# A change to a kernel

A Trainium2 kernel in raw Bass. Each change is traced through the code before it is run; then its result is given, and at the end why.

## The inputs

From the reference program:

~~~python
D_MODEL = 1024
BATCH = 1
SEQ = 512
DEPTH = 2
CHUNK = 64
Q_BLOCK = 128
EPS = 1e-6
MLA_HEADS = 6
MLA_Q_RANK = 256
MLA_KV_RANK = 128
MLA_NOPE = 64
MLA_ROPE = 32
MLA_V = 64
ROPE_THETA = 10000.0
DIFF_HEADS = 6
DIFF_QK = 32
DIFF_V = 2 * DIFF_QK
CH_HEADS = 4
CH_HD = 64
CH_LEFT = 8
CH_BAND = (CH_LEFT + 1) * CHUNK
REL_MAX = 256
N_REL = REL_MAX + CHUNK
MLA_WIDTH = MLA_HEADS * MLA_V
DIFF_WIDTH = DIFF_HEADS * DIFF_V
CH_WIDTH = CH_HEADS * CH_HD
MIX_WIDTH = MLA_WIDTH + DIFF_WIDTH + CH_WIDTH
IN_MLA = MLA_Q_RANK + MLA_KV_RANK + MLA_ROPE
IN_DIFF = 2 * DIFF_HEADS * 2 * DIFF_QK + DIFF_HEADS * DIFF_V
IN_CH = 3 * CH_WIDTH
IN_WIDTH = IN_MLA + IN_DIFF + IN_CH
D_FF = 2816
CONV_W = 3
DEPTH_2 = 1
N_HEADS_ATTN = 8
HEAD_DIM = 64
D_ATTN = N_HEADS_ATTN * HEAD_DIM
D_SSM = D_MODEL // 2
SSM_GROUP = 16
N_SSM_GROUPS = D_SSM // SSM_GROUP
SSM_STATE = 64
DT_MIN = 1e-3
DT_MAX = 1e-1
N_EXPERT_GROUPS = 4
EXPERTS_PER_GROUP = 8
TOP_K = 2
D_EXPERT = D_MODEL // 4
def setup_inputs(seed=0):
    out = dict(first_inputs(seed))
    for name, value in second_inputs(seed + 1).items():
        if name != "x":
            out[name + "_2"] = value
    return out
def setup_inputs(seed=0):
    import zlib
    import numpy as np
    out = dict(_drawn_inputs(seed))
    spreads = {}
    factors = {'mla_q_norm': 3.001,
     'mla_kv_norm': 2.957,
     'diff_norm': 3.172,
     'mla_out_norm': 2.887,
     'chunk_out_norm': 4.49,
     'norm_mix_g_2': 2.827,
     'q_norm_g_2': 7.855,
     'k_norm_g_2': 5.667,
     'ssm_A_re_2': 64.0,
     'ssm_B_im_2': 2.765,
     'ssm_C_re_2': 2.673,
     'b_router_group_2': 29.057,
     'b_router_expert_2': 8.0,
     'ssm_C_im_2': 2.835,
     'norm_ffn_g_2': 3.905}
    for name, (base, spread) in spreads.items():
        noise = np.random.default_rng([zlib.crc32(name.encode()), seed]).standard_normal(out[name].shape)
        drawn = base * np.exp(spread * noise) if base else spread * noise
        out[name] = __import__('jax').numpy.asarray(drawn.astype(out[name].dtype))
    for name, factor in factors.items():
        out[name] = (out[name] * factor).astype(out[name].dtype)
    return out
~~~

## The kernel

This version passes the check below. Parts that the changes do not touch are left out, as marked.

~~~python
import math
from contextlib import ExitStack
import concourse.bass as bass
from concourse import mybir
F32 = mybir.dt.float32
F32R = mybir.dt.float32r
I32 = mybir.dt.int32
ALU = mybir.AluOpType
ACT = mybir.ActivationFunctionType
AX_X = mybir.AxisListType.X
P = 128
T = 512
D = 1024
KD = D // P
NQ = T // P
LAYERS = 2
EPS = 1e-6
Q_RANK, KV_RANK, NOPE, ROPE, MLA_H, MLA_V = 256, 128, 64, 32, 6, 64
# ... lines 19 to 21 left out
JF = D_FF // P
MLA_SCALE = (NOPE + ROPE) ** -0.5
DIFF_SCALE = DIFF_QK ** -0.5
CH_SCALE = CH_HD ** -0.5
MASKED = -1e30
VCOLS = DIFF_H * DIFF_V + CH_H * CH_HD
SLOT = 2 * KD * P
RING = 3
FEATURE_BLOCKS = 7
TOKEN_BLOCKS = 3
BLOCKS_PROJ = FEATURE_BLOCKS + TOKEN_BLOCKS
BLOCKS_MLA = 2
BLOCKS_OUT = 4
BLOCKS_FFN_IN = JF
BLOCKS_FFN_OUT = 2 * KD
BLOCK_MLA = BLOCKS_PROJ
BLOCK_OUT = BLOCK_MLA + BLOCKS_MLA
BLOCK_FFN_IN = BLOCK_OUT + BLOCKS_OUT
BLOCK_FFN_OUT = BLOCK_FFN_IN + BLOCKS_FFN_IN
LAYER_BLOCKS = BLOCK_FFN_OUT + BLOCKS_FFN_OUT
assert LAYER_BLOCKS % RING == 0
BODY = 2 * RING
OUT_BUFFER = [n % 3 if n < BLOCKS_FFN_OUT - 2 else n % 2 for n in range(BLOCKS_FFN_OUT)]
ACTS_FIRST = 19
SPLIT_FFN = BLOCKS_PROJ + BLOCKS_OUT
SPLIT_OUT = SPLIT_FFN + JF
SPLITS = SPLIT_OUT + BLOCKS_FFN_OUT
H_HIGH_AT = 33
IN_WORK = H_HIGH_AT - JF - 6
# ... lines 51 to 61 left out
PAR_W = _at
# ... lines 63 to 100 left out
BETWEEN = {n - 1: ("token", n // NQ, n % NQ) for n in range(TOKEN_BLOCKS * NQ)}
BETWEEN.update({13 + 2 * n: name for n, name in enumerate(SMALL)})
assert 13 + 2 * SMALL.index(("uq", MLA_H - 1)) < FIRST_MLA - 4 and TOKEN_BLOCKS * NQ < 13
def attention_order():
    order = [BETWEEN[-1]]
    scored = 0
    for t in range(NPB + VALUE_LAG + NQ):
# ... lines 108 to 112 left out
        if 0 <= pair < PAIRS and kc < NQ:
            order.append(("heads", pair, kc))
        if LAG <= t < NPB + LAG:
            order.append(("turn", t - LAG))
# ... lines 117 to 137 stand in the diff
X_PARTS = 4
def squares_at(i, k, part=0):
    return SQUARES_AT[i] + ((2 * k + 1 - part) if i == FINAL else k) + 1
# ... lines 141 to 147 stand in the diff
    if n < BLOCK_MLA:
        return "token", n - FEATURE_BLOCKS, NQ - 1
    if n < BLOCK_OUT:
# ... lines 151 to 156 left out
def block_words(n):
    if n == FEATURE_BLOCKS + 2:
        return KD * P
    if n == BLOCK_MLA:
        return 2 * MLA_H * P
    if n == BLOCK_MLA + 1:
        return 2 * MLA_H * MLA_V
    if n >= BLOCK_FFN_OUT:
        return JF // 2 * P
    return SLOT
FH, FD = 8, 64
SSM = D // 2
SG, SC, SN = 32, 16, 64
# ... lines 170 to 221 left out
def attention2_order():
    order = []
# ... lines 224 to 280 left out
def fixed(p):
    return isinstance(p, int) and p < STEPS
# ... lines 283 to 290 stand in the diff
    with ExitStack() as ctx:
        def sb(name, shape, dt=F32):
            return ctx.enter_context(nc.sbuf_tensor(name, shape, dt))
        def sem(name):
            return ctx.enter_context(nc.semaphore(name))
        def second_names(*parts):
            with ExitStack() as place:
                return [place.enter_context(nc.sbuf_tensor(name, shape, dt)) for name, shape, dt in parts]
        x = sb("x", [P, KD, T])
        w_low, ring = [None] * RING, [None] * RING
# ... lines 301 to 304 left out
        par = sb("par", [P, PAR_W])
# ... lines 306 to 312 left out
        rstd = sb("rstd", [P, 2, T])
# ... lines 314 to 316 left out
        (h_low,) = second_names(("h_low", [P, KD, T], F32R))
        h = sb("h", [P, KD, T])
        (w_low[0],) = second_names(("w_low0", [P, SLOT], F32R))
        ring[0] = sb("ring0", [P, SLOT])
        (experts,) = second_names(("experts", [P, EXPERT_SLOTS * EXPERT_WORDS], F32))
        w_high = second_names(("before_w_high", [P, 6 * T], F32), *[(f"w_high{n}", [P, SLOT], F32R) for n in range(2)])[1:]
# ... lines 323 to 328 stand in the diff
        trig = extra[:, 4 * T:5 * T]
        pos_i = extra[:, 5 * T:6 * T].bitcast(I32)
        tmp = [extra[:, (2 + EXTRA_PROBS + n) * T:(3 + EXTRA_PROBS + n) * T] for n in range(4)]
        dist = extra[:, (6 + EXTRA_PROBS) * T:]
        h_high = second_names(("before_h_high", [P, H_HIGH_AT * T], F32), ("h_high", [P, KD, T], F32R))[1]
# ... lines 334 to 341 stand in the diff
        def part(words):
            used[0] += words
            assert used[0] <= 22 * 1024
            return work[:, used[0] - words:used[0]]
# ... lines 346 to 377 left out
        act_high += [rstd_high[:]] + [h_high[:, n, :] for n in range(JF - EARLY)]
        sum_tiles = [work[:, (JF + 1 + n) * T:(JF + 2 + n) * T] for n in range(5)]
        table_tmp = [work[:, (41 + n) * T:(42 + n) * T] for n in range(3)]
# ... lines 381 to 386 stand in the diff
            if i == FFN2:
                return late_square[:, 0:T], (late_square[:, T:2 * T], rstd[:, 0, :])
            if part:
                return rstd[:, 0, :], (sum_tiles[3], sum_tiles[4])
# ... lines 391 to 453 left out
        bank = [ctx.enter_context(nc.psum_tensor(f"bank{b}", [P, T], F32)) for b in range(8)]
        def c(name, n=None):
            lo, hi = CON[name]
            return con[:, lo:hi] if n is None else con[:, lo + n:lo + n + 1]
# ... lines 458 to 460 left out
        def g(name, n):
            lo = PAR[name][0]
            return par[:, lo + n:lo + n + 1]
        pe_done = sem("pe_done")
# ... lines 465 to 474 left out
        par_in = sem("par_in")
# ... lines 476 to 479 left out
        squares = sem("squares")
# ... lines 481 to 486 stand in the diff
        mla_rstd = sem("mla_rstd")
# ... lines 488 to 510 left out
        h_split = sem("h_split")
        w_rounded = sem("w_rounded")
        w_split = sem("w_split")
# ... lines 514 to 519 left out
        ffn_act = sem("ffn_act")
# ... lines 521 to 597 left out
        def _(sp):
# ... lines 599 to 604 left out
            def load(l, n, src):
                if n >= RING:
                    sp.wait_ge(pe_done, done(l, *last_use(n - RING)))
                else:
                    sp.wait_ge(pe_done, done(l, *last_use(n - RING + LAYER_BLOCKS)) - PER_LAYER)
                sp.dma_start(ring[n % RING][:, 0:block_words(n)], src).then_inc(arrived[n % RING], 16)
            for l in range(LAYERS):
                if l:
                    sp.wait_ge(ffn_act, l * JF)
                sp.dma_start(par[:], a["par"][l]).then_inc(par_in, 16)
                for n in range(RING):
                    load(l, n, a["w_feature"][l * FEATURE_BLOCKS + n])
                if l == 0:
                    sp.dma_start(con2[:], a["con2"]).then_inc(con2_in, 16)
                if l:
# ... lines 620 to 638 left out
                with sp.Fori(1, JF // RING) as r:
                    for s in range(RING):
                        sp.wait_ge(pe_done, r * (2 * RING) + (done(l, "ffn_in", s, 1) - 2 * RING))
                        slot = (BLOCK_FFN_IN + s) % RING
                        sp.dma_start(ring[slot][:], a["w_ffn_in"][l * JF + r * RING + s]).then_inc(arrived[slot], 16)
                for n in range(JF // RING * RING, JF):
                    load(l, BLOCK_FFN_IN + n, a["w_ffn_in"][l * JF + n])
                for n in range(BLOCKS_FFN_OUT):
                    load(l, BLOCK_FFN_OUT + n, a["w_ffn_out"][l * BLOCKS_FFN_OUT + n])
            def load2(n, src):
                if n >= RING:
                    sp.wait_ge(pe_done, done2(*last_use2(n - RING)))
                else:
                    sp.wait_ge(pe_done, done(LAYERS - 1, *last_use(n - RING + LAYER_BLOCKS)))
                sp.dma_start(ring[n % RING][:], src).then_inc(arrived[n % RING], 16)
            load2(B2_U, a["w2_in"][0])
            sp.wait_ge(pe_done, done(LAYERS - 1, *last_use(B2_S - RING + LAYER_BLOCKS)))
# ... lines 656 to 734 left out
        def _(pe):
            order = []
            def finish(ins, *name):
                order.append(name)
                return ins.then_inc(pe_done, 1)
            def weights(l, n):
                pe.wait_ge(arrived[n % RING], l * (LAYER_BLOCKS // RING * 16) + 16 * (n // RING + 1))
                return ring[n % RING]
            def keep_busy(dst, count):
                for _ in range(count):
                    pe.matmul(dst[:], c("ones"), con[:, 0:T], start=True, stop=True)
            def norm_sum(i, dst, *name, part=0, idle=None):
                acc, pair = square_tiles(i, part)
                pe.wait_ge(summed, sums_at(i, KD - 2, part))
                pe.matmul(dst[:], c("ones"), acc, start=True, stop=False)
                if idle is not None:
                    keep_busy(idle, 1)
                pe.wait_ge(squares, squares_at(i, KD - 1, part))
                finish(pe.matmul(dst[:], c("ones"), pair[(KD - 1) % 2], start=False, stop=True), *name)
# ... lines 754 to 767 stand in the diff
                    pe.matmul(dst, high[:, at], h_low[:, k, :], start=False, stop=False)
                    return pe.matmul(dst, low[:, at], h_high[:, k, :], start=False, stop=p == KD - 1)
                def first_two(i, n0, slot, names, b0=0):
                    pe.wait_ge(w_split, l * SPLITS + (n0 + 1))
                    for p, k in enumerate(TILE_ORDER[i]):
                        pe.wait_ge(h_split, l * (3 * KD) + (i * KD + p + 1))
                        for s in range(2):
# ... lines 775 to 807 stand in the diff
                for k in range(2):
                    ins = pe.matmul(bank[4][:], c("ones"), sq3[:, k, :], start=k == 0, stop=k == 1)
                finish(ins, "sum_q", 0)
                pe.wait_ge(mla_squares, l * 3 + 3)
                pe.wait_ge(feature_out, l * 14 + 12)
                finish(pe.matmul(bank[3][:], c("ones"), sq3[:, 2, :], start=True, stop=True), "sum_kv", 0)
                def token_tile(b, tc):
# ... lines 815 to 818 left out
                    if tc == 0:
                        pe.wait_ge(w_split, l * SPLITS + (n + 1))
# ... lines 821 to 915 left out
                for b in range(1, BLOCKS_OUT):
                    pe.wait_ge(w_split, l * SPLITS + (BLOCKS_PROJ + b + 1))
                    for s in range(2):
                        m = 2 * b + s
                        pe.wait_ge(x_added, l * (2 * KD) + (m - 1))
                        for k in range(KD):
# ... lines 922 to 929 stand in the diff
                    for s in range(2):
# ... lines 931 to 946 stand in the diff
                for j in range(BODY, JF // BODY * BODY):
                    order.extend([("ffn_in", j, 0), ("ffn_in", j, 1)])
                for j in range(JF // BODY * BODY, JF):
                    ffn_in((BLOCK_FFN_IN + j) % RING, j, j, l * (2 * JF) + (2 * j - 3))
                def ffn_out(m, lo, hi):
                    n = 2 * m + lo // (JF // 2)
                    high, low = w_high[OUT_BUFFER[n]], w_low[(BLOCK_FFN_OUT + n) % RING]
                    dst = bank[4 + m % 2][:]
                    pe.wait_ge(w_split, l * SPLITS + (SPLIT_OUT + n + 1))
# ... lines 956 to 971 left out
                for m in range(2, KD):
# ... lines 973 to 979 stand in the diff
            keep_busy(bank[2], 1)
# ... lines 981 to 987 left out
            pe.wait_ge(w_split, U_SPLIT)
            for k in range(KD):
                pe.wait_ge(h_split, H2_SPLITS + k + 1)
# ... lines 991 to 994 left out
            def mid_tile(i):
                name, n = MID_TILES[i][0], B2_MID + i // 2
                high, low = mid_high[i // 2 % 2], w_low[n % RING]
# ... lines 998 to 1292 left out
        def _(pool):
# ... lines 1294 to 1425 left out
        def _(act):
            def root(i):
                act.activation(rstd[:, 0, :], bank[7][:], ACT.Ln, scale=1.0 / D, bias=c("eps")).then_inc(logs, 1)
                act.wait_ge(logs, i + 1)
                act.activation(rstd[:, 1, :], rstd[:, 0, :], ACT.Exp, scale=-0.5).then_inc(rstd_ready, 1)
            def square(i, k, part=0):
# ... lines 1432 to 1434 left out
                act.activation(pair[k % 2] if k else acc, x[:, k, :], ACT.Square, scale=joint_gains[:, k:k + 1] if part else 1.0)\
                   .then_inc(squares, 1)
            act.preload_act_table_set("natural_log_exp_and_others")
# ... lines 1438 to 1455 stand in the diff
                if l == 0:
                    act.wait_ge(con2_in, 16)
                    act.activation(s5[:, 15, :], c2("log_dt"), ACT.Exp).then_inc(s5_act, 1)
                for t in range(14):
                    if l == 0 and t == 3:
# ... lines 1461 to 1464 left out
                        act.wait_ge(trig_angle, 12)
# ... lines 1466 to 1471 stand in the diff
                        act.wait_ge(roped, l * (MLA_H + 2) + 1)
                        act.activation(stat[:, 0, 0:1], c("eps"), ACT.Copy).then_inc(feature_out, 1)
                        act.wait_ge(feature_out, l * 14 + 3)
                        for k in range(3):
                            act.activation(sq3[:, k, :], cqkv[:, k, :], ACT.Square).then_inc(mla_squares, 1)
                    else:
                        scale = 1.0 if 7 <= t < 10 or t >= 12 else (c("diff_q", t - 4) if t < 7 else CH_SCALE)
                        dst = {4: 0, 5: 1, 6: 2, 7: 3, 8: 4, 9: 5, 10: 6, 11: 7, 12: 8, 13: 9}[t]
                        act.activation(qk[:, dst, :], bank[t % 4][:], ACT.Copy, scale=scale).then_inc(feature_out, 1)
                    if t % 2 and t < 13:
                        round_weights((t + 3) // 2, (t + 3) // 2 % 2)
                def mla_roots():
                    act.wait_ge(pe_done, done(l, "sum_q", 0))
                    act.activation(tmp[2][:], bank[4][:], ACT.Ln, scale=1.0 / Q_RANK, bias=c("eps")).then_inc(mla_logs, 1)
                    act.wait_ge(pe_done, done(l, "sum_kv", 0))
                    act.activation(tmp[3][:], bank[3][:], ACT.Ln, scale=1.0 / KV_RANK, bias=c("eps")).then_inc(mla_logs, 1)
                    act.wait_ge(mla_logs, l * 2 + 2)
                    act.activation(tmp[2][:], tmp[2][:], ACT.Exp, scale=-0.5).then_inc(mla_rstd, 1)
# ... lines 1490 to 1510 left out
                for u, (kind, hd, m, i) in enumerate(MAPS):
# ... lines 1512 to 1514 left out
                    act.activation(probs[u % PBUF][:, 0:nk], probs[u % PBUF][:, 0:nk], ACT.Exp, bias=stat[:, 0, u:u + 1],
                                   scale=-1.0, accum_out=rsum[:, u:u + 1]).then_inc(exped, 1)
# ... lines 1517 to 1536 left out
                for n, k in enumerate(TILE_OF_PAIR):
# ... lines 1538 to 1540 left out
                    act.activation(osq[:, k, :], h[:, k, :], ACT.Square).then_inc(out_squares, 1)
                for n, (lo, hi) in enumerate(OUT_NORM_TILES):
                    act.wait_ge(pe_done, done(l, "out_norm", n))
                    width = 64 if hi == lo + 1 else (hi - lo) * P
                    act.activation(orst[n][:], bank[n][:], ACT.Ln, scale=1.0 / width, bias=c("eps")).then_inc(out_logs, 1)
                for n in range(5):
                    act.wait_ge(out_logs, l * 5 + (n + 1))
                    act.activation(orst[n][:], orst[n][:], ACT.Exp, scale=-0.5).then_inc(out_rstd, 1)
                for p, k in enumerate(TILE_ORDER[1]):
                    act.wait_ge(out_normed, l * KD + (p + 1))
                    act.activation(h_high[:, k, :], h[:, k, :], ACT.Copy).then_inc(h_rounded, 1)
                    if p == 1:
                        round_weights(BLOCK_OUT + 1, 1)
# ... lines 1554 to 1568 stand in the diff
                                       scale=conv_g(2, s, j), bias=conv_g(3, s, j)).then_inc(conv_base, 1)
                def silu(par_, ready):
                    act.wait_ge(conv_done, ready)
                    act.activation(sil[par_], conv[2 * par_ + 1], ACT.Silu).then_inc(silued, 1)
                def conv_g(tap, s, j):
                    lo = PAR["conv_w"][0] + tap * 2 * JF + s * JF
# ... lines 1575 to 1582 stand in the diff
                    for n in range(lo, hi):
                        act.wait_ge(ffn_act, l * JF + (n + 1))
                        act.activation(act_high[n], act_ff[:, n, :], ACT.Copy).then_inc(act_rounded, 1)
# ... lines 1586 to 1606 left out
                if l + 1 == LAYERS:
# ... lines 1608 to 1610 left out
                    act.activation(joint_gains, joint_gains, ACT.Exp, scale=0.5).then_inc(s5_act, 1)
                    act.wait_ge(s5_act, 5)
                for m in range(KD):
# ... lines 1614 to 1619 left out
                        act.wait_ge(pe_done, done(l, "ffn_out", m))
                        round_out(2 * m + 3)
# ... lines 1622 to 1633 stand in the diff
            act.activation(wf_split[:, 0, :], c2("w_f"), ACT.Copy).then_inc(w_rounded, 1)
            act.wait_ge(arrived[B2_S % RING], RING0 + 16 * (B2_S // RING + 1))
            act.activation(bmat.rearrange("p a c n -> p (a c n)"), ring[B2_S % RING][:, 0:2 * ST * SPC], ACT.Copy).then_inc(b_copied, 1)
            act.wait_ge(pe_done, done2("norm2", 0))
            act.activation(sum_tiles[3], bank[6][:], ACT.Ln, scale=1.0 / D, bias=eps_squared).then_inc(final_log, 1)
            act.wait_ge(final_log, 1)
            act.activation(rstd[:, 0, :], sum_tiles[3], ACT.Exp, scale=-0.5).then_inc(final_act, 1)
            act.wait_ge(pe_done, done2("norm2", 1))
            act.activation(sum_tiles[1], bank[7][:], ACT.Ln, scale=1.0 / D, bias=c("eps")).then_inc(final_log, 1)
            act.wait_ge(final_log, 2)
            act.activation(rstd[:, 1, :], sum_tiles[1], ACT.Exp, scale=-0.5).then_inc(final_act, 1)
            def mid_weights(b):
# ... lines 1646 to 1649 left out
                act.activation(mid_high[b % 2][:], ring[n % RING][:], ACT.Copy).then_inc(w_rounded, 1)
# ... lines 1651 to 1741 left out
            for u in range(FH * NQ):
                nk = (u % NQ + 1) * P
                act.wait_ge(maxed2, u + 1)
                act.activation(probs2[:, u % PBUF2, 0:nk], probs2[:, u % PBUF2, 0:nk], ACT.Exp, bias=stat[:, 0, u:u + 1],
                               scale=-1.0, accum_out=rsum[:, u:u + 1]).then_inc(exped2, 1)
# ... lines 1747 to 1811 left out
        def _(dve):
# ... lines 1813 to 1877 left out
            def s5_factors():
# ... lines 1879 to 1898 left out
                assert made[0] == S5_STEPS
            for l in range(LAYERS):
                def lower(slot, par_, words, count, lo=0):
                    dve.wait_ge(w_rounded, count)
# ... lines 1903 to 1929 stand in the diff
                   .then_inc(lam_step, 1)
                dve.wait_ge(lam_step, l * 5 + 1)
                dve.reduce_sum(lam[:, 0:2], lamp[:].rearrange("p (a d) -> p a d", a=2), AX_X).then_inc(lam_step, 1)
                lower_proj(2)
                dve.wait_ge(lam_exp, l + 1)
                dve.tensor_tensor(lam[:, 4:5], lam[:, 3:4], lam[:, 2:3], ALU.subtract).then_inc(lam_step, 1)
                dve.wait_ge(lam_step, l * 5 + 3)
                dve.tensor_tensor(lam[:, 5:6], lam[:, 4:5], g("lam_init", 0), ALU.subtract).then_inc(lam_step, 1)
                lo = PAR["diff_norm"][0]
                dve.tensor_scalar(gdiff[:], par[:, lo:lo + 3], g("one_minus_lam_init", 0), None, ALU.mult).then_inc(lam_step, 1)
# ... lines 1940 to 1964 left out
                def normalise_cqkv():
                    for k in range(3):
                        dve.wait_ge(mla_rstd, l * 2 + (1 if k < 2 else 2))
                        gain = g("q_norm", k) if k < 2 else g("kv_norm", 0)
# ... lines 1969 to 2049 left out
                    inverted += 1
                for n in range((NPB - 1 - HEAD_EVAC) // PAIR + 1, PAIRS):
# ... lines 2052 to 2059 stand in the diff
                    for k in range(lo, hi):
                        p = TILE_OF_PAIR.index(k)
                        gain = g("mla_out", k) if k < 3 else (gdiff[:, k - 3:k - 2] if k < 6 else g("chunk_out", k - 6))
                        dve.scalar_tensor_tensor(h[:, k, :], h[:, k, :], gain, orst[n][:], ALU.mult, ALU.mult)\
# ... lines 2064 to 2069 left out
                for m in range(KD):
# ... lines 2071 to 2073 left out
                    dve.tensor_tensor(x[:, m, :], x[:, m, :], bank[5 + m % 2][:], ALU.add).then_inc(x_added, 1)
                    if m in (1, 3):
# ... lines 2076 to 2085 stand in the diff
                def conv_rest(j, jj):
                    par_ = jj % 2
# ... lines 2088 to 2100 left out
                    dve.tensor_tensor(hidden_j, sil[par_].rearrange("p (a t) -> p a t", a=1),
                                      conv[2 * par_].rearrange("p (a t) -> p a t", a=1), ALU.mult).then_inc(ffn_act, 1)
# ... lines 2103 to 2130 left out
                for m in range(KD):
# ... lines 2132 to 2143 left out
                    if m >= 2:
                        if l + 1 < LAYERS:
                            add_square(l * 2 + 2, m - 1)
# ... lines 2147 to 2152 stand in the diff
                dve.wait_ge(w_rounded, at)
                dve.tensor_tensor(w_low[n % RING][:], ring[n % RING][:], high[:], ALU.subtract).then_inc(w_split, 1)
            def split_mid(b):
                lower_block(B2_MID + b, mid_high[b % 2], MID_SPLIT + b)
            def lower_tile2(at, src, high, low):
                dve.wait_ge(h_rounded, at)
                dve.tensor_tensor(low, src, high, ALU.subtract).then_inc(h_split, 1)
            dve.wait_ge(w_rounded, F_SPLIT)
            dve.tensor_tensor(wf_split[:, 1, :], c2("w_f"), wf_split[:, 0, :], ALU.subtract).then_inc(w_split, 1)
# ... lines 2162 to 2257 left out
            def normalise_qk(t, s_):
                dst = qa if t < 4 else ka
                gain = s5[:, 16, 0:1] if t < 4 else c2("k_gain")
# ... lines 2261 to 2533 left out
def layout(inputs):
# ... lines 2535 to 2543 left out
    L = LAYERS
# ... lines 2545 to 2571 left out
    par = np.zeros((L, P, PAR_W), f)
# ... lines 2573 to 2594 left out
    feature = np.r_[0:kr, kr - 64:kr + ROPE, swapped, df:df + 2 * dqk, ch:ch + 2 * cw]
# ... lines 2596 to 2643 left out
    at, takes = np.array(QUAD_AT + [LISTS - 1])[quad], np.array(SINGLES + [0])[quad]
# ... lines 2645 to 2650 left out
    order = np.r_[ucol:ucol + SSM, 0:fcol]
# ... lines 2652 to 2656 left out
    for gi in range(SG):
        st, half_ = divmod(gi, 2)
        ch0, n0 = gi % 8 * SC, half_ * SN
# ... lines 2660 to 2689 left out
~~~

## The check

Each version is built for the chip and then run in the instruction-level simulator with its race detector on. The run must end, and the outputs must be finite and agree with the reference within bounds. A version can fail by a data race, a semaphore race, a deadlock, NaN or inf, wrong values, a read of memory that it has not written, or a refusal by the build. The simulator fills memory that was never written with NaN and refuses most reads of bytes that still belong to an earlier tile.

## Change 1, to the kernel above

~~~diff
--- before.py
+++ after.py
@@ -117,21 +117,22 @@
         if t in BETWEEN:
             order.append(BETWEEN[t])
     return order
-def layer_outputs():
-    out = [("norm", 0), ("plain", 0)]
+def layer_outputs(l):
+    raw = [[("raw", norm, k) for k in range(KD - 1)] for norm in range(2)]
+    out = [("norm", 0)] + raw[0] if l == 0 else raw[0][:2] + [("norm", 0)] + raw[0][2:]
     out += [("feature", t) for t in range(2 * FEATURE_BLOCKS)]
     out += [("sum_q", 0), ("sum_kv", 0)]
     out += attention_order()
     out += [("out_norm", n) for n in range(5)]
     out += [("w_out", m) for m in range(KD)]
-    out += [("norm", 1), ("plain", 1)]
+    out += raw[1][:2] + [("norm", 1)] + raw[1][2:]
     out += [("ffn_in", j, s) for j in range(JF) for s in range(2)]
     out += [("ffn_half", 0), ("ffn_half", 1), ("ffn_out", 0), ("ffn_out", 1)]
     out += [(name, m) for m in range(2, KD) for name in ("ffn_half", "ffn_out")]
     return out
-LAYER_OUT = layer_outputs()
-PER_LAYER = len(LAYER_OUT)
-PLACE = {name: n + 1 for n, name in enumerate(LAYER_OUT)}
+LAYER_OUT = [layer_outputs(l) for l in range(LAYERS)]
+PER_LAYER = len(LAYER_OUT[0])
+PLACE = [{name: n + 1 for n, name in enumerate(names)} for names in LAYER_OUT]
 SQUARES_AT = (0, KD, 2 * KD, 3 * KD, 4 * KD, 6 * KD)
 SUMS_AT = (0, 0, KD - 2, 2 * (KD - 2), 3 * (KD - 2), 5 * (KD - 2))
 FINAL, FFN2 = 2 * LAYERS, 2 * LAYERS + 1
@@ -141,7 +142,7 @@
 def sums_at(i, k, part=0):
     return SUMS_AT[i] + ((2 * (k - 1) + 1 - part) if i == FINAL else k - 1) + 1
 def done(l, *name):
-    return l * PER_LAYER + (PER_LAYER + PLACE[name])
+    return l * PER_LAYER + (PER_LAYER + PLACE[l][name])
 def last_use(n):
     if n < FEATURE_BLOCKS:
         return "feature", 2 * n + 1
@@ -283,8 +284,7 @@
 def pass_set(p):
     return p % 2 if fixed(p) else 0
 OUT_NORM_TILES = [(3, 4), (4, 5), (5, 6), (6, 8), (0, 3)]
-PLAIN = 2
-SPLIT_ORDER = tuple(range(PLAIN, KD)) + tuple(range(PLAIN))
+SPLIT_ORDER = tuple(range(4, KD)) + tuple(range(4))
 TILE_ORDER = (SPLIT_ORDER, TILE_OF_PAIR, SPLIT_ORDER)
 assert TILE_OF_PAIR == tuple(k for lo, hi in OUT_NORM_TILES for k in range(lo, hi))
 def build(nc, a, out):
@@ -323,6 +323,7 @@
         spare_high, _, tmp_high = second_names(("spare_high", [P, CH_H, T], F32R), ("between_highs", [P, 10 * T], F32),
                                              ("tmp_high", [P, 2, T], F32R))
         w2_first = second_names(*[(f"w2_first{n}", [P, SLOT], F32R) for n in range(2)])
+        raw_pos = second_names(("before_raw_pos", [P, 5 * T], F32), ("raw_pos", [P, T], F32R))[1]
         extra = sb("extra", [P, (4 + 1 + 1 + EXTRA_PROBS) * T + P * NQ * (NQ + 1) // 2])
         spare = extra[:, 0:CH_H * T].rearrange("p (h t) -> p h t", h=CH_H)
         rel = extra[:, 6 * T:(6 + CH_H) * T].rearrange("p (h t) -> p h t", h=CH_H)
@@ -334,8 +335,8 @@
         h2_high, *mid_high, _, us_split, ys_split, mixed_both = second_names(
             ("h2_high", [P, KD, T], F32R), ("mid_high0", [P, SLOT], F32R), ("mid_high1", [P, SLOT], F32R), ("before_us", [P, 4 * T], F32),
             ("us_split", [P, SLOT], F32R), ("ys_split", [P, SLOT], F32R), ("mixed_both", [P, 2 * KD, T], F32R))
-        act_low, _, act_high_first = second_names(
-            ("act_low", [P, JF, T], F32R), ("between", [P, 6 * T], F32), ("act_high_first", [P, IN_WORK, T], F32R))
+        act_low, between, act_high_first = second_names(
+            ("act_low", [P, JF, T], F32R), ("between", [P, 6, T], F32R), ("act_high_first", [P, IN_WORK, T], F32R))
         tail = second_names(("before_tail", [P, 44 * T - 2 * NQ * P - 256], F32), ("tail", [P, 2 * NQ * P + 256], F32))[1]
         work = sb("work", [P, 22 * 1024])
         used = [0]
@@ -381,6 +382,14 @@
         both_gains = s5[:, 17, 0:KD]
         joint_gains = s5[:, 18, 0:KD]
         eps_squared = s5[:, 19, 0:1]
+        raw_places = [h_low[:, n, :] for n in range(4, KD)] + [h_high[:, n, :] for n in range(KD - 2, KD)]
+        raw_places += [between[:, n, :] for n in (0, 4, 5)] + [raw_pos[:]] + [h_low[:, n, :] for n in range(4)]
+        raw_places += [act_low[:, n, :] for n in range(2)]
+        def raw_high(l, norm, k):
+            return act_low[:, k, :] if norm or l == 0 else raw_places[2 * k]
+        def raw_low(l, norm, k):
+            return act_low[:, KD + k, :] if norm or l == 0 else raw_places[2 * k + 1]
+        first_squares = work[:, 18 * T:(18 + KD) * T].rearrange("p (k t) -> p k t", k=KD)
         late_square = work[:, 28 * T - 5 * T // 2:28 * T - T // 2]
         assert (EARLY_EXPERTS * EXPERT_WORDS + KD * 2 * DE) - (4 + 1 + 1 + EXTRA_PROBS) * T - P * NQ * (NQ + 1) // 2 == 28 * T - 5 * T // 2
         def square_tiles(i, part=0):
@@ -481,6 +490,9 @@
         logs = sem("logs")
         rstd_ready = sem("rstd_ready")
         normed = sem("normed")
+        raw_made = sem("raw_made")
+        raw_split = sem("raw_split")
+        raw_scaled = sem("raw_scaled")
         feature_out = sem("feature_out")
         mla_squares = sem("mla_squares")
         mla_logs = sem("mla_logs")
@@ -754,14 +766,12 @@
             pe.sem_inc(pe_done, PER_LAYER)
             pe.wait_ge(con_in, 16)
             for l in range(LAYERS):
-                if l:
-                    norm_sum(l * 2, bank[7], "norm", 0, idle=bank[6])
-                else:
+                if l == 0:
                     for k in range(KD):
                         pe.wait_ge(squares, squares_at(0, k))
-                        ins = pe.matmul(bank[7][:], c("ones"), h[:, k, :], start=k == 0, stop=k == KD - 1)
+                        ins = pe.matmul(bank[7][:], c("ones"), first_squares[:, k, :], start=k == 0, stop=k == KD - 1)
                     finish(ins, "norm", 0)
-                keep_busy(bank[6], 2 if l else 3)
+                    keep_busy(bank[6], 2)
                 def three(dst, high, low, at, k, p=None):
                     p = k if p is None else p
                     pe.matmul(dst, high[:, at], h_high[:, k, :], start=p == 0, stop=False)
@@ -775,33 +785,38 @@
                             ins = three(bank[b0 + s][:], w_high[0], w_low[slot], slice((k * 2 + s) * P, (k * 2 + s + 1) * P), k, p)
                             if p == KD - 1:
                                 finish(ins, *names[s])
-                def first_two_plain(norm, i, n, n0, names):
-                    w = weights(l, n)
-                    for k in range(PLAIN):
-                        pe.wait_ge(normed, l * (2 * KD) + (norm * KD + k + 1))
+                def raw_block(norm, n, n0, names):
+                    pe.wait_ge(w_split, l * SPLITS + (n0 + 1))
+                    for k in range(KD):
+                        if k == 2 and (l or norm):
+                            norm_sum(l * 2 + norm, bank[7], "norm", norm)
+                        pe.wait_ge(raw_split, (l * 2 + norm) * KD + (k + 1))
+                        high, low = raw_high(l, norm, k), raw_low(l, norm, k)
                         for s in range(2):
-                            ins = pe.matmul(bank[s][:], w[:, (k * 2 + s) * P:(k * 2 + s + 1) * P], h[:, k, :], start=k == 0, stop=False)
-                    finish(ins, "plain", norm)
-                    pe.wait_ge(w_split, l * SPLITS + (n0 + 1))
-                    for k in range(PLAIN, KD):
-                        pe.wait_ge(h_split, l * (3 * KD) + (i * KD + k - PLAIN + 1))
-                        for s in range(2):
-                            ins = three(bank[s][:], w_high[0], w_low[n % RING], slice((k * 2 + s) * P, (k * 2 + s + 1) * P), k, k)
+                            at = slice((k * 2 + s) * P, (k * 2 + s + 1) * P)
+                            pe.matmul(bank[s][:], w_high[0][:, at], high, start=k == 0, stop=False)
+                            pe.matmul(bank[s][:], w_high[0][:, at], low, start=False, stop=False)
+                            ins = pe.matmul(bank[s][:], w_low[n % RING][:, at], high, start=False, stop=k == KD - 1)
                             if k == KD - 1:
                                 finish(ins, *names[s])
-                def wait_plain(i, p):
-                    if p >= KD - PLAIN:
+                        if k < KD - 1:
+                            finish(ins, "raw", norm, k)
+                def second_block(i, n, n0, names):
+                    pe.wait_ge(w_split, l * SPLITS + (n0 + 1))
+                    for p, k in enumerate(SPLIT_ORDER):
                         pe.wait_ge(h_split, l * (3 * KD) + (i * KD + p + 1))
-                first_two_plain(0, 0, 0, 0, [("feature", 0), ("feature", 1)])
-                for n in range(1, FEATURE_BLOCKS):
+                        for s in range(2):
+                            ins = three(bank[2 + s][:], w_high[1], w_low[n % RING], slice((k * 2 + s) * P, (k * 2 + s + 1) * P), k, p)
+                            if p == KD - 1:
+                                finish(ins, *names[s])
+                raw_block(0, 0, 0, [("feature", 0), ("feature", 1)])
+                second_block(0, 1, 1, [("feature", 2), ("feature", 3)])
+                for n in range(2, FEATURE_BLOCKS):
                     pe.wait_ge(w_split, l * SPLITS + (n + 1))
                     for s in range(2):
                         t = 2 * n + s
-                        if t >= 4:
-                            pe.wait_ge(feature_out, l * 14 + (t - 3))
+                        pe.wait_ge(feature_out, l * 14 + (t - 3))
                         for p, k in enumerate(SPLIT_ORDER):
-                            if t == 2:
-                                wait_plain(0, p)
                             ins = three(bank[t % 4][:], w_high[n % 2], w_low[n % RING], slice((k * 2 + s) * P, (k * 2 + s + 1) * P), k, p)
                         finish(ins, "feature", t)
                 pe.wait_ge(mla_squares, l * 3 + 2)
@@ -922,8 +937,6 @@
                             ins = three(bank[5 + m % 2][:], w_high[b % 2], w_low[(BLOCK_OUT + b) % RING],
                                         slice((k * 2 + s) * P, (k * 2 + s + 1) * P), k)
                         finish(ins, "w_out", m)
-                norm_sum(l * 2 + 1, bank[7], "norm", 1, idle=bank[4])
-                keep_busy(bank[4], 2)
                 def ffn_in(slot, j, jj, used_up):
                     par_ = jj % 2
                     pe.wait_ge(w_split, j + (l * SPLITS + (SPLIT_FFN + 1)))
@@ -931,16 +944,15 @@
                         if used_up is not None:
                             pe.wait_ge(conv_done, used_up + s)
                         for p, k in enumerate(SPLIT_ORDER):
-                            if isinstance(j, int) and j == 1 and s == 0:
-                                wait_plain(2, p)
                             ins = three(bank[2 * par_ + s][:], w_high[par_], w_low[slot], slice((k * 2 + s) * P, (k * 2 + s + 1) * P), k, p)
                         if isinstance(j, int):
                             finish(ins, "ffn_in", j, s)
                         else:
                             ins.then_inc(pe_done, 1)
-                first_two_plain(1, 2, BLOCK_FFN_IN, SPLIT_FFN, [("ffn_in", 0, 0), ("ffn_in", 0, 1)])
-                for j in range(1, BODY):
-                    ffn_in((BLOCK_FFN_IN + j) % RING, j, j, l * (2 * JF) + (2 * j - 3) if j >= 2 else None)
+                raw_block(1, BLOCK_FFN_IN, SPLIT_FFN, [("ffn_in", 0, 0), ("ffn_in", 0, 1)])
+                second_block(2, BLOCK_FFN_IN + 1, SPLIT_FFN + 1, [("ffn_in", 1, 0), ("ffn_in", 1, 1)])
+                for j in range(2, BODY):
+                    ffn_in((BLOCK_FFN_IN + j) % RING, j, j, l * (2 * JF) + (2 * j - 3))
                 with pe.Fori(1, JF // BODY) as r:
                     for s in range(BODY):
                         ffn_in((BLOCK_FFN_IN + s) % RING, r * BODY + s, s, r * (2 * BODY) + (l * (2 * JF) + (2 * s - 3)))
@@ -973,7 +985,7 @@
                     pe.wait_ge(x_added, l * (2 * KD) + (KD + m - 1))
                     ffn_out(m, 0, JF // 2)
                     ffn_out(m, JF // 2, JF)
-            assert order == LAYERS * LAYER_OUT
+            assert order == sum(LAYER_OUT, [])
             del order[:]
             norm_sum(FINAL, bank[6], "norm2", 0, part=1, idle=bank[2])
             norm_sum(FINAL, bank[7], "norm2", 1)
@@ -1438,18 +1450,33 @@
             act.wait_ge(con_in, 16)
             for k in range(KD):
                 act.wait_ge(x_in[k * X_PARTS // KD], 16)
-                act.activation(h[:, k, :], x[:, k, :], ACT.Square).then_inc(squares, 1)
+                act.activation(first_squares[:, k, :], x[:, k, :], ACT.Square).then_inc(squares, 1)
+            act.wait_ge(par_in, 16)
+            def round_raw(l, norm, k):
+                act.activation(raw_high(l, norm, k), x[:, k, :], ACT.Copy, scale=g("ffn_norm" if norm else "attn_norm", k))\
+                   .then_inc(raw_made, 1)
             for l in range(LAYERS):
                 def round_weights(n, par_, words=SLOT, lo=0, at=l):
                     act.wait_ge(arrived[n % RING], at * (LAYER_BLOCKS // RING * 16) + 16 * (n // RING + 1))
                     act.activation(w_high[par_][:, lo:words], ring[n % RING][:, lo:words], ACT.Copy).then_inc(w_rounded, 1)
                 if l == 0:
-                    round_weights(0, 0, lo=PLAIN * 2 * P)
-                round_weights(1, 1)
+                    round_raw(0, 0, 0)
+                    round_raw(0, 0, 1)
+                    round_weights(0, 0)
+                    for k in range(2, 5):
+                        round_raw(0, 0, k)
+                else:
+                    round_weights(1, 1)
                 act.wait_ge(pe_done, done(l, "norm", 0))
                 root(l * 2)
-                for k in TILE_ORDER[0]:
-                    act.wait_ge(normed, l * (2 * KD) + (k + 1))
+                if l == 0:
+                    for k in range(5, KD):
+                        round_raw(0, 0, k)
+                    round_weights(1, 1)
+                for p, k in enumerate(SPLIT_ORDER):
+                    if l and k == KD - 2:
+                        act.wait_ge(pe_done, done(l, "raw", 0, 2))
+                    act.wait_ge(normed, l * (2 * KD) + (p + 1))
                     act.activation(h_high[:, k, :], h[:, k, :], ACT.Copy).then_inc(h_rounded, 1)
                 act.wait_ge(lam_step, l * 5 + 2)
                 act.activation(lam[:, 2:4], lam[:, 0:2], ACT.Exp).then_inc(lam_exp, 1)
@@ -1466,6 +1493,8 @@
                         act.activation(trig[:], table_tmp[0][:], ACT.Sin).then_inc(trig_sin, 1)
                         act.preload_act_table_set("natural_log_exp_and_others")
                     act.wait_ge(pe_done, done(l, "feature", t))
+                    if t < 2:
+                        act.wait_ge(raw_scaled, l * 4 + (t + 1))
                     if t < 3:
                         act.activation(cqkv[:, t, :], bank[t % 4][:], ACT.Copy).then_inc(feature_out, 1)
                     elif t == 3:
@@ -1554,15 +1583,18 @@
                 for m in range(KD):
                     if m in (1, 3, 5):
                         act.wait_ge(pe_done, done(l, "w_out", m))
-                        round_weights(BLOCK_OUT + m // 2 + 2, m // 2 % 2, lo=PLAIN * 2 * P if m == 5 else 0)
+                        round_weights(BLOCK_OUT + m // 2 + 2, m // 2 % 2)
                     act.wait_ge(x_added, l * (2 * KD) + (m + 1))
                     square(l * 2 + 1, m)
+                    round_raw(l, 1, m)
                 round_weights(BLOCK_FFN_IN + 1, 1)
                 act.wait_ge(pe_done, done(l, "norm", 1))
                 root(l * 2 + 1)
                 def conv_tap(j, par_, ready, free):
                     for s in range(2):
                         act.wait_ge(pe_done, ready + s)
+                        if j == 0:
+                            act.wait_ge(raw_scaled, l * 4 + (s + 3))
                         if free is not None:
                             act.wait_ge(ffn_act, free)
                         act.activation(conv[2 * par_ + s], bank[2 * par_ + s][:], ACT.Identity,
@@ -1575,8 +1607,8 @@
                     if isinstance(j, int):
                         return par[:, lo + j:lo + j + 1]
                     return par[:, bass.ds(j + lo, 1)]
-                for p, k in enumerate(TILE_ORDER[2]):
-                    act.wait_ge(normed, l * (2 * KD) + (KD + k + 1))
+                for p, k in enumerate(SPLIT_ORDER):
+                    act.wait_ge(normed, l * (2 * KD) + (KD + p + 1))
                     act.activation(h_high[:, k, :], h[:, k, :], ACT.Copy).then_inc(h_rounded, 1)
                 words = block_words(BLOCK_FFN_OUT)
                 def round_acts(lo, hi):
@@ -1622,12 +1654,15 @@
                     else:
                         act.wait_ge(pe_done, done(l, "ffn_half", m))
                         if l + 1 < LAYERS:
-                            round_weights(0, 0, lo=PLAIN * 2 * P, at=l + 1)
+                            round_weights(0, 0, at=l + 1)
                         else:
                             round_weights(B2_U, 0, at=LAYERS)
                     act.wait_ge(x_added, l * (2 * KD) + (KD + m + 1))
                     if l + 1 < LAYERS:
                         square(l * 2 + 2, m)
+                        if m == 0:
+                            act.wait_ge(par_in, l * 16 + 32)
+                        round_raw(l + 1, 0, m)
                     else:
                         square(FINAL, m, part=1)
                         square(FINAL, m)
@@ -1903,27 +1938,41 @@
                     dve.tensor_tensor(w_low[slot][:, lo:words], ring[slot][:, lo:words], w_high[par_][:, lo:words],
                                       ALU.subtract).then_inc(w_split, 1)
                 def lower_proj(n, l=l):
-                    lower(n % RING, n % 2, block_words(n), l * SPLITS + (n + 1), PLAIN * 2 * P if n == 0 and l < LAYERS else 0)
+                    lower(n % RING, n % 2, block_words(n), l * SPLITS + (n + 1))
                 def lower_tile(i, p):
                     k = TILE_ORDER[i][p]
                     dve.wait_ge(h_rounded, l * (3 * KD) + (i * KD + p + 1))
                     dve.tensor_tensor(h_low[:, k, :], h[:, k, :], h_high[:, k, :], ALU.subtract).then_inc(h_split, 1)
-                def normalise_and_split(norm, i, gain):
+                def normalise_and_split(norm, i, gain, names):
                     dve.wait_ge(rstd_ready, l * 2 + (norm + 1))
-                    for k in range(KD + 2):
-                        if k < KD:
+                    for n in range(KD + 2):
+                        if n < KD:
+                            k = SPLIT_ORDER[n]
+                            if l and norm == 0 and k % 2 == 0:
+                                dve.wait_ge(pe_done, done(l, "raw", 0, {4: 0, 6: 1, 0: 5, 2: 6}[k]))
                             dve.scalar_tensor_tensor(h[:, k, :], x[:, k, :], gain(k), rstd[:, 1, :], ALU.mult, ALU.mult)\
                                .then_inc(normed, 1)
-                        if k > PLAIN + 1:
-                            lower_tile(i, k - 2 - PLAIN)
-                    dve.wait_ge(pe_done, done(l, "plain", norm))
-                    for p in range(KD - PLAIN, KD):
-                        lower_tile(i, p)
+                        if n > 1:
+                            lower_tile(i, n - 2)
+                        if l == 0 and norm == 0 and n == 3:
+                            lower_proj(1)
+                    for s in range(2):
+                        dve.wait_ge(pe_done, done(l, *names[s]))
+                        dve.tensor_tensor(bank[s][:], bank[s][:], rstd[:, 1, :], ALU.mult).then_inc(raw_scaled, 1)
+                def lower_raw(l, norm, k):
+                    dve.wait_ge(raw_made, (l * 2 + norm) * KD + (k + 1))
+                    dve.scalar_tensor_tensor(raw_low(l, norm, k), x[:, k, :], g("ffn_norm" if norm else "attn_norm", k), raw_high(l, norm, k),
+                                             ALU.mult, ALU.subtract).then_inc(raw_split, 1)
                 if l == 0:
+                    dve.wait_ge(par_in, 16)
+                    lower_raw(0, 0, 0)
+                    lower_raw(0, 0, 1)
                     lower_proj(0)
-                lower_proj(1)
-                dve.wait_ge(par_in, l * 16 + 16)
-                normalise_and_split(0, 0, lambda k: g("attn_norm", k))
+                    for k in range(2, KD):
+                        lower_raw(0, 0, k)
+                else:
+                    lower_proj(1)
+                normalise_and_split(0, 0, lambda k: g("attn_norm", k), [("feature", 0), ("feature", 1)])
                 lo = PAR["lam"][0]
                 lam4 = par[:, lo:lo + 4 * DIFF_QK].rearrange("p (a b d) -> p a b d", a=2, b=2)
                 dve.tensor_tensor(lamp[:].rearrange("p (a d) -> p a d", a=2), lam4[:, :, 0, :], lam4[:, :, 1, :], ALU.mult)\
@@ -2052,8 +2101,7 @@
                     head_evac(n)
                 def lower_in(j, jj):
                     n = BLOCK_FFN_IN + jj
-                    lower(n % RING, jj % 2, SLOT, j + (l * SPLITS + (SPLIT_FFN + 1)),
-                          PLAIN * 2 * P if isinstance(j, int) and j == 0 else 0)
+                    lower(n % RING, jj % 2, SLOT, j + (l * SPLITS + (SPLIT_FFN + 1)))
                 lower_w_out(0)
                 for n, (lo, hi) in enumerate(OUT_NORM_TILES):
                     dve.wait_ge(out_rstd, l * 5 + (n + 1))
@@ -2076,10 +2124,13 @@
                         lower_w_out(m // 2 + 2)
                     if m >= 2:
                         add_square(l * 2 + 1, m - 1)
+                    if m:
+                        lower_raw(l, 1, m - 1)
                     if m == 5:
                         lower_in(0, 0)
+                lower_raw(l, 1, KD - 1)
                 lower_in(1, 1)
-                normalise_and_split(1, 2, lambda k: g("ffn_norm", k))
+                normalise_and_split(1, 2, lambda k: g("ffn_norm", k), [("ffn_in", 0, 0), ("ffn_in", 0, 1)])
                 def conv_g(tap, s, j):
                     lo = PAR["conv_w"][0] + tap * 2 * JF + s * JF
                     return par[:, lo + j:lo + j + 1] if isinstance(j, int) else par[:, bass.ds(j + lo, 1)]
@@ -2147,6 +2198,12 @@
                         else:
                             add_square(FINAL, m - 1, part=1)
                             add_square(FINAL, m - 1)
+                    if l + 1 < LAYERS and m:
+                        if m == 1:
+                            dve.wait_ge(par_in, l * 16 + 32)
+                        lower_raw(l + 1, 0, m - 1)
+                if l + 1 < LAYERS:
+                    lower_raw(l + 1, 0, KD - 1)
                 dve.wait_ge(x_added, l * (2 * KD) + 2 * KD)
                 dve.memset(lam[:, 7:8], 0.0).then_inc(layer_end, 1)
             def lower_block(n, high, at):
~~~

### Trace

1. Hunks in diff order.
 - Place table: `layer_outputs(l)` puts seven `("raw", norm, k)` entries per norm in place of one `plain`. `PLACE` becomes per layer and `done` indexes it.
 - `PLAIN` goes; `SPLIT_ORDER` becomes 4..7, 0..3.
 - New names: `raw_pos` at `extra[5T:6T]`, `between` as [P, 6, T] F32R, `raw_places`, `raw_high`, `raw_low`, and `first_squares` at work 18T..26T.
 - New semaphores: `raw_made`, `raw_split`, `raw_scaled`.
 - PE: `raw_block` on banks 0 and 1 with `norm_sum` into bank 7 inside it; `second_block` on banks 2 and 3; the `plain` waits and some `keep_busy` go.
 - ACT: squares move to `first_squares`, `round_raw` is added, whole weight blocks are rounded, there are waits on `raw_scaled`, and a wait on `par_in` sits in the FFN-out loop.
 - DVE: `lower_raw`, a new normalising order, in-place scaling of banks 0 and 1, and a wait on `par_in` in the FFN-out loop.
 - The SP stream has no hunk.

2. Place table. Does PE finish in table order? In layer 0 PE finishes `norm`, then raw 0..6, then feature 0 and 1, since `if k == 2 and (l or norm)` is false. In layer 1 it finishes raw 0, raw 1, norm, raw 2..6. Norm 1 does the same in both layers. At k=7 only `names[s]` is finished. Both layers have equal length, so one `PER_LAYER` serves, and `assert order == sum(LAYER_OUT, [])` holds over these parts. The SP loop's stride of `2 * RING` needs consecutive `ffn_in` entries, and they still are.

3. Arithmetic. The raw block sums W·(gain·x), and DVE multiplies banks 0 and 1 by `rstd[:, 1, :]`, a per-token column factor. That equals the product with the normalised input. `raw_low` is x·gain − high, where `raw_high` is the same product rounded. The scaling op has one PSUM input, one SBUF input and an fp32 PSUM output, which the Trainium skill's PSUM page allows for VectorE.

4. Readers of the scaled banks. ACT waits `raw_scaled` at `l * 4 + (t + 1)` for t = 0, 1, and at `l * 4 + (s + 3)` for the first conv tap. Four increments per layer give 1, 2, 3, 4 and then 5..8, which agree. Is `if j == 0` safe when `j` is a register expression? The behaviour of `==` there is not printed. If the comparison were merely truthy, the extra wait would already be met. No verdict rests on it.

5. Raw tiles in layer 1. `raw_places` has 4+2+3+1+4+2 = 16 entries. k=0 takes h_low 4, 5; k=1 takes h_low 6, 7; k=2 takes h_high 6, 7; k=3 takes between 0, 4; k=4 takes between 5 and `raw_pos`; k=5 takes h_low 0, 1; k=6 takes h_low 2, 3; k=7 takes act_low 0, 1. `h_low` is a second name for the bytes of `h`, so writing `h` could destroy unread raw tiles. The map `{4: 0, 6: 1, 0: 5, 2: 6}` waits for raw 0 before h[4], raw 1 before h[6], raw 5 before h[0] and raw 6 before h[2]. The odd tiles follow on the same queue. For h_high 6, ACT waits `done(l, "raw", 0, 2)`. These hazards close.

6. Raw tiles elsewhere. For layer 0 and for norm 1 they occupy act_low 0..15, that is work 0..16T, clear of `first_squares` at 18T. Which `part` views overlap them, `cqkv` included, stands in lines left out. Whether those bytes coincide cannot be told.

7. The `par` waits. In layer 0's FFN-out loop ACT has, at m=0, `act.wait_ge(par_in, l * 16 + 32)`, that is 32, before `round_raw(1, 0, 0)`. DVE has the same wait at m=1, before `lower_raw(1, 0, 0)`. Who raises `par_in` to 32? SP issues `sp.dma_start(par[:], a["par"][l]).then_inc(par_in, 16)` once per layer. Layer 0's gives 16, so 32 needs the l=1 trip.

8. When does SP reach l=1? Its queue first runs all of layer 0's `for n in range(BLOCKS_FFN_OUT): load(l, BLOCK_FFN_OUT + n, ...)`, sixteen loads. `load` waits `done(l, *last_use(n - RING))`. The last load, FFN-out block 15, waits for the last use of block 12. By `n = 2 * m + lo // (JF // 2)` in `ffn_out`, block 12 is the first half of m=6. The exact body of `last_use` is left out, but no correct last use of block 12 precedes PE's m=6 work. Only after that wait does SP reach the `ffn_act` wait and the `par` transfer of layer 1.

9. Can PE reach m=6 while `par_in` is 16? At m=6 it first passes `pe.wait_ge(x_added, l * (2 * KD) + (KD + m - 1))`, which is 8+6−1 = 13. DVE's eight adds in the out-projection loop give 8. FFN-out m=0 gives 9 and m=1 gives 10. Later in the m=1 trip DVE meets `if m == 1: dve.wait_ge(par_in, l * 16 + 32)` and stops, so `x_added` stays at 10. PE passes m=2 (needs 9) and m=3 (needs 10), then blocks at m=4, which needs 11. ACT may hold things up sooner: it is stuck in its m=0 trip, so the weight roundings of its m≥1 trips never happen.

10. Is there an escape? Could another queue or an earlier transfer raise `par_in`? The replaced DVE wait was `l * 16 + 16`, one increment of 16 per layer, and the l=1 trip of the printed SP loop is that second one. Lines 599 to 604 are not shown, but an additional increment there would have made the old layer-1 wait meaningless. Could SP run ahead? Its waits sit in its own stream in front of the transfer, so it cannot. Before the change, layer 1's `par_in` wait stood after the whole FFN-out loop on DVE, where the l=1 load could be reached.

11. The cycle is: DVE m=1 waits for `par_in` 32; that waits for SP to pass the load of block 15; that waits for PE at m=6; that waits for `x_added` 13; that waits for DVE to get beyond m=1. No timing breaks it. Every wait before it in layer 0 can be met: `raw_split` counts 1..16, `raw_made` 1..16, and the first `par_in` wait of 16 is the first transfer SP issues in its layer loop.

12. Weighing. The cycle at the end of layer 0 is certain on every schedule. The overlap in step 6 and the comparison in step 4 come earlier but are only possible, resting on unseen lines. The forecast is that the kernel builds, works through layer 0 up to FFN-out, and then stops with SP, PE, ACT and DVE waiting on each other.

Verdict before the run: it deadlocks (chance of passing: 4 in 100).

### Result

The version deadlocked.

~~~text
DeadlockException: Deadlock detected!
simulate(): machine quiescent with 43 timeline(s) still parked — deadlock:
  core 0 I-10949: parked on SemWait { wait: SyncWait { sync_type: semaphore, id: 165, ant_name: Some("layer_end"), wait_mode: sem_ge_imm, wait_value: Some(2), wait_reg: None }, receive_overhead_ns: 35 }
  core 0 I-12556: parked on SemWait { wait: SyncWait { sync_type: semaphore, id: 114, ant_name: Some("par_in"), wait_mode: sem_ge_imm, wait_value: Some(32), wait_reg: None }, receive_overhead_ns: 8 }
  core 0 I-15517: parked on SemWait { wait: SyncWait { sync_type: semaphore, id: 156, ant_name: Some("w_rounded"), wait_mode: sem_ge_imm, wait_value: Some(42), wait_reg: None }, receive_overhead_ns: 7 }
  core 0 I-161: parked on SemWait { wait: SyncWait { sync_type: semaphore, id: 100, ant_name: Some("pe_done"), wait_mode: sem_ge_imm, wait_value: Some(624), wait_reg: None }, receive_overhead_ns: 0 }
  core 0 I-3511: parked on SemWait { wait: SyncWait { sync_type: semaphore, id: 157, ant_name: Some("w_split"), wait_mode: sem_ge_imm, wait_value: Some(42), wait_reg: None }, receive_overhead_ns: 29 }
[cut]
~~~

## Trying a fix

Steps 7 to 11 found this fault: the parked `par_in` wait for 32 is step 7's wait, and layer 1's `par` transfer stands behind the loads of step 8. A repair must issue that transfer before load 6, the first that can need work beyond `ffn_out` 0.

~~~diff
--- before.py
+++ after.py
@@ -622,7 +622,6 @@
                 sp.dma_start(ring[n % RING][:, 0:block_words(n)], src).then_inc(arrived[n % RING], 16)
             for l in range(LAYERS):
-                if l:
-                    sp.wait_ge(ffn_act, l * JF)
-                sp.dma_start(par[:], a["par"][l]).then_inc(par_in, 16)
+                if l == 0:
+                    sp.dma_start(par[:], a["par"][l]).then_inc(par_in, 16)
                 for n in range(RING):
                     load(l, n, a["w_feature"][l * FEATURE_BLOCKS + n])
@@ -657,4 +656,7 @@
                     load(l, BLOCK_FFN_IN + n, a["w_ffn_in"][l * JF + n])
                 for n in range(BLOCKS_FFN_OUT):
+                    if l + 1 < LAYERS and n == 2 * RING:
+                        sp.wait_ge(ffn_act, (l + 1) * JF)
+                        sp.dma_start(par[:], a["par"][l + 1]).then_inc(par_in, 16)
                     load(l, BLOCK_FFN_OUT + n, a["w_ffn_out"][l * BLOCKS_FFN_OUT + n])
             def load2(n, src):
~~~

Loads 0 to 5 reuse slots of blocks up to 2, likely free by `ffn_out` 0, which precedes both new waits. The kept wait for 22 `ffn_act` increments still protects layer 0's convolution gains, and `par_in` still totals 32. The risks are a later layer-0 reader of `par` in a left-out line, and a hidden overlap of the raw tiles, which the deadlock kept from running. Success is more likely than not. Chance of passing: 70 in 100.

The patched version failed with a data race.

~~~text
RaceCondition: Single-core race (core 0)
READ(act_low) without proper synchronization with prior op WRITE(work) which is Pool instruction #571, but this READ is only synchronized with Pool instructions through #114.
Prior Instruction I-10949 :  PL Memset wait:S[layer_end]>=2 out=[dt.float32@work_set+2162688:[[22528, 32], [1, 6144]]] mode=Const constant=0  update:S[padded]++1
Current Instruction I-3944 :  PE Matmult wait:S[raw_split]>=24 out=[dt.float32@bank0_set:[[512, 128], [1, 512]]] in=[dt.float32r@act_low_set:[[11264, 128], [1, 512]], dt.float32r@w_high0_set+1792:[[2048, 128], [1, 128]]] start_tensor_calc=False stop_tensor_calc=False tile_size=(128, 128) tile_position=(0, 0) 
~~~

### A second try, on top of the first

The run shows that the first cause was right: the deadlock is gone, and a fault that it hid now shows. The Matmult waits for `raw_split` 24 = (1*2+0)*8+7+1, layer 1's tile k=7, and reads `act_low` tile 0. The Pool Memset starts at word 2162688 = 96*22528 and clears partitions 96 to 127 of work 0 to 12T, over tiles 0 and 1, where `raw_places` put that tile's two halves. It waits for `layer_end` 2, likely raised by DVE's increment at the end of layer 0, before PE has read the tile. A repair must release Pool only after features 0 and 1. Moving that increment behind layer 1's `normalise_and_split`, which waits for both, needs no other free bytes.

~~~diff
--- before.py
+++ after.py
@@ -1976,4 +1976,6 @@
                     lower_proj(1)
                 normalise_and_split(0, 0, lambda k: g("attn_norm", k), [("feature", 0), ("feature", 1)])
+                if l:
+                    dve.memset(lam[:, 7:8], 0.0).then_inc(layer_end, 1)
                 lo = PAR["lam"][0]
                 lam4 = par[:, lo:lo + 4 * DIFF_QK].rearrange("p (a b d) -> p a b d", a=2, b=2)
@@ -2208,5 +2210,6 @@
                     lower_raw(l + 1, 0, KD - 1)
                 dve.wait_ge(x_added, l * (2 * KD) + 2 * KD)
-                dve.memset(lam[:, 7:8], 0.0).then_inc(layer_end, 1)
+                if l + 1 == LAYERS:
+                    dve.memset(lam[:, 7:8], 0.0).then_inc(layer_end, 1)
             def lower_block(n, high, at):
                 dve.wait_ge(w_rounded, at)
~~~

DVE's waits for both features put every read of a raw tile before the increment, so Pool's memset follows them. The two printed increments remain two. The printed path through `raw_block`, the root and `normalise_and_split` waits for nothing from Pool, so no new cycle appears there. The risks are a left-out waiter on `layer_end` and another hidden overlap later in layer 1. Passing is somewhat more likely than not. Chance of passing: 68 in 100.

The patched version passed the check.

The run confirms both repairs in the simulator; nothing was run on a chip. "Steps 7 to 11 found this fault" is too wide: steps 9 and 11 misplace the stop. "every read of a raw tile" holds in layer 1 for norm 0 alone; layer 1's norm 1 tiles are read later. That `layer_end` counts 2 after layer 0 was a guess at left-out lines. Neither "must" of the tries holds: PE's parked wait for block 5 shows blocks 3 and 4 done, so loads 6 and 7 could likely still be passed and a transfer before load 8 would have served; and raw tile 7 could instead have stood in bytes that Pool does not clear. Pool gives up its overlap with layer 1's first block.

## Why change 1 failed

The increment that a wait needs must not itself need, through other queues, anything that stands behind that wait. Before the change, DVE's `par_in` wait for layer 1 stood after the FFN-out loop, when SP could reach the load; the change moved it into that loop and added one on ACT at m=0, which is likely the `par_in` wait shown parked. A chip would hang too: the cycle is independent of timing, and the Trainium skill's page on debugging hangs names unsatisfiable semaphore waits as a cause.

The second rule: a signal that frees bytes must follow their last reader. Before the change, the last use of `act_low` in layer 0 was FFN-out, so a signal at the layer's end was late enough. The change keeps the two halves of layer 1's k=7 raw tile there beyond that signal, and left it where it was.

The trace in hindsight. The forecast was right. Steps 7, 8 and 10 decided it. Step 9 is false in "PE passes m=2 (needs 9) and m=3 (needs 10), then blocks at m=4": by SPLIT_OUT = 36, a `w_split` wait for 42 is for block 5, the second half of m=2, so PE stops inside m=2. Step 9's remark that ACT may hold things up sooner is the likelier cycle; steps 9 and 11 stop DVE at its `par_in` wait, while DVE is likely parked at `w_rounded` 42. Step 8 rested on the unseen body of `last_use`.

Step 5 lists act_low 0, 1 for k=7 and ends with "These hazards close", but looks only at the `h` and `h_high` tiles; Pool's memset raced there. Step 6 doubts layer 0 and norm 1, where the patched version ran without a race. Step 4's `j == 0` caused no fault in the runs.

To carry over. When a wait for a reloaded buffer is moved earlier, find the load in the issuing queue and check that every wait ahead of it can be met while the new waiter stands still. When a tile is kept past a layer's end, check the signal that frees its bytes too.
